# Modulated attention-convolution block, then a gated block with gathered expert rows

A Trainium2 kernel in raw Bass, and a series of changes to it. Each change is traced through the code, then its result is given.

The kernel records instructions into five queues (`pe`, `dv`, `ac`, `po`, `sp`); each `do` adds one to its queue's semaphore and returns a token, and later instructions wait on tokens, so order across engines comes only from semaphore waits. Weights stream through the eight-slot `ring`; most are split into high and low parts in `WR`, and are multiplied with split activations in `HR` or `AR` by three matmuls per block into rotating PSUM banks. `WF`, `HF` and `AA` are float32 tensors allocated over the same bytes after `WR`, `HR` and `AR` are given back. The first half is feed-forward, attention plus convolution, and feed-forward; the second is a gated block. The last stage computes queries, picks 128 indices per token, gathers rows of `"pu"` and `"pv"` into freed buffers, and accumulates weighted rows in PSUM before storing `yN`.

## The inputs

The reference program's inputs, by name, type and shape:

~~~text
x: float32 [1, 256, 1024]
c: float32 [1, 1024]
ctx: float32 [1, 256, 1024]
c_ctx: float32 [1024]
w_ada: float32 [1, 1024, 9216]
b_ada: float32 [1, 9216]
norm_ffn1: float32 [1, 1024]
w_ffn1_in: float32 [1, 1024, 5632]
w_ffn1_out: float32 [1, 2816, 1024]
norm_mix: float32 [1, 1024]
w_mix_in: float32 [1, 1024, 2304]
q_norm: float32 [1, 64]
k_norm: float32 [1, 64]
conv_w: float32 [1, 3, 512]
attn_out_norm: float32 [1, 512]
conv_out_norm: float32 [1, 512]
w_mix_out: float32 [1, 1024, 1024]
norm_ffn2: float32 [1, 1024]
w_ffn2_in: float32 [1, 1024, 5632]
w_ffn2_out: float32 [1, 2816, 1024]
final_norm: float32 [1024]
positions_2: int32 [1, 256]
norm1_g_2: float32 [1, 1024]
w_in_2: float32 [1, 1024, 4164]
v_norm_g_2: float32 [1, 512]
v_norm_b_2: float32 [1, 512]
spatial_w_2: float32 [1, 4, 128, 128]
spatial_b_2: float32 [1, 4, 128]
kv_norm_g_2: float32 [1, 256]
w_uk_2: float32 [1, 256, 128]
w_uv_2: float32 [1, 256, 128]
q_norm_g_2: float32 [1, 128]
k_norm_g_2: float32 [1, 128]
w_a_out_2: float32 [1, 512, 1024]
w_b_out_2: float32 [1, 512, 1024]
w_o_2: float32 [1, 1024, 1024]
norm2_g_2: float32 [1, 1024]
peer_wq_2: float32 [1, 1024, 2048]
peer_subkeys_2: float32 [1, 8, 2, 128, 128]
peer_u_2: float32 [1, 16384, 1024]
peer_v_2: float32 [1, 16384, 1024]
~~~

## The kernel

This version passes the check below. Parts that the changes do not touch are left out, as marked.

~~~python
from contextlib import ExitStack
import numpy as np
import concourse.bass as bass
from concourse import mybir
F32 = mybir.dt.float32
U32 = mybir.dt.uint32
I32 = mybir.dt.int32
ALU = mybir.AluOpType
ACT = mybir.ActivationFunctionType
AX = mybir.AxisListType.X
EPS = 1e-6
BIG = 1e30
NS = 8
NSP = 4
AHEAD = 3
FR = mybir.dt.float32r
CV = {}
CVN = 0
for _n, _w in [("c2", 16), ("b_ada", 72), ("g_ffn1", 8), ("g_mix", 8), ("g_ffn2", 8), ("g_fin", 8),
               ("g_n1", 8), ("g_n2", 8), ("qn", 1), ("kn", 1), ("conv", 12), ("aon", 4), ("con", 4),
               ("kvn", 2), ("qn2", 1), ("kn2", 1)]:
    CV[_n] = (CVN, CVN + _w)
    CVN += _w
KC = {}
KCN = 0
# ... lines 26 to 29 left out
class Queue:
    def __init__(self, sem):
        self.sem, self.count, self.items, self.seen = sem, 0, [], {}
    def wait(self, *tokens):
        for t in tokens:
            if t is None:
                continue
            if isinstance(t, list):
                self.wait(*t)
                continue
            sem, value = t
            if self.seen.get(sem.name, 0) >= value:
                continue
            self.seen[sem.name] = value
            self.items.append(lambda e, s=sem, v=value: e.wait_ge(s, v))
    def do(self, fn, *tokens):
        self.wait(*tokens)
        self.count += 1
        self.items.append(lambda e: fn(e).then_inc(self.sem, 1))
        return (self.sem, self.count)
    def quiet(self, fn, *tokens):
        self.wait(*tokens)
        self.items.append(fn)
    def dma(self, dst, src, sem, *tokens):
        self.wait(*tokens)
        self.items.append(lambda e: e.dma_start(dst, src).then_inc(sem, 16))
    def run(self, eng):
        for f in self.items:
            f(eng)
def program(nc, T, out, dbg=None):
    ctx = ExitStack()
    with ctx:
        def sb(name, shape, dt=F32):
            return ctx.enter_context(nc.sbuf_tensor(name, shape, dt))
        def sem(name):
            return ctx.enter_context(nc.semaphore(name))
        pe, dv, ac, po, sp = (Queue(sem("q_" + n)) for n in ("pe", "dve", "act", "pool", "sp"))
        psum = [ctx.enter_context(nc.psum_tensor(f"ps{i}", [128, 512], F32)) for i in range(8)]
        ring = sb("ring", [128, NS, 1024])
        with ExitStack() as once:
            WR, HR, AR = (once.enter_context(nc.sbuf_tensor(n, [128, w], FR))
                          for n, w in (("WR", 8192), ("HR", 8192), ("AR", 11264)))
        WF, HF, AA = (sb(n, [128, w]) for n, w in (("WF", 8192), ("HF", 8192), ("AF", 11264)))
        WS = WR[:, :].rearrange("p (s h c) -> p s h c", s=NSP, h=2)
        Hs = HR[:, :].rearrange("p (h k t) -> p h k t", h=2, k=8)
        XT = sb("XT", [128, 8, 512])
        AB = sb("AB", [128, 6144])
        F = sb("F", [128, 3, 512])
# ... lines 78 to 81 left out
        M = sb("M", [128, 72, 2])
# ... lines 83 to 87 left out
        def C(n):
            return cv[:, CV[n][0]:CV[n][1]]
        def K(n):
            return kc[:, KC[n][0]:KC[n][1]]
# ... lines 92 to 94 left out
        def bank():
            while True:
                b = turn[1][turn[0] % len(turn[1])]
                turn[0] += 1
                if b not in held:
                    return b
# ... lines 101 to 104 left out
        hooks = []
        def fetch(src, n_cols, *first):
            n = len(raw_free)
            dst = ring[:, n % NS, 0:n_cols]
            sp.dma(dst, src, s_w[n % NS], raw_free[n - NS] if n >= NS else None, *first)
            raw_free.append(None)
            return dst, (s_w[n % NS], 16 * (n // NS + 1)), n
        def load(src, nk, nc_):
            dst, t, n = fetch(src, nk * nc_)
            return dst.rearrange("p (k c) -> p k c", k=nk), t, n
        def load_split(src, nk, nc_):
            cols = nk * nc_
            dst, (ws, wv), n = fetch(src, cols)
# ... lines 118 to 124 left out
            gone = ws_free[m - NSP] if m >= NSP else None
            at[0].append(lambda e: e.wait_ge(ws, wv))
            if gone:
                at[0].append(lambda e: e.wait_ge(*gone))
            at[0].append(lambda e: e.copy(hi, dst).then_inc(s_hi, 1))
            at[1].append(lambda e: e.wait_ge(s_hi, m + 1))
            at[1].append(lambda e: e.tensor_tensor(lo, dst, hi.bitcast(F32), ALU.subtract).then_inc(s_lo, 1))
            raw_free[n] = (s_lo, m + 1)
            ws_free.append(None)
            return [v.rearrange("p (k c) -> p k c", k=nk) for v in (hi, lo)], (s_lo, m + 1), m
        def mm3(o, l, r, first, last, *tokens, mark=False):
            for i, (a, b_) in enumerate(((0, 0), (0, 1), (1, 0))):
                f = (lambda e, i=i, a=a, b_=b_: e.matmul(o, l[a], r[b_], start=(first and i == 0),
# ... lines 138 to 141 left out
        def group(o, pairs, *tokens):
            n = len(pairs)
            for i, (l, r) in enumerate(pairs):
                f = (lambda e, l=l, r=r, i=i: e.matmul(o, l, r, start=(i == 0), stop=(i == n - 1)))
                if i == n - 1:
                    t = pe.do(f, *tokens)
                else:
                    pe.quiet(f, *tokens)
            return t
        def group3(o, ls, rs, *tokens):
# ... lines 152 to 154 left out
            return t
        def parts(dst, src, *tokens):
            t = dv.do(lambda e: e.tensor_copy(dst[0], src), *tokens)
            return dv.do(lambda e: e.tensor_tensor(dst[1], src, dst[0].bitcast(F32), ALU.subtract), t)
        def Hp(k, a, b_):
            return (Hs[:, 0, k, a:b_], Hs[:, 1, k, a:b_])
        s_c = sem("s_c")
# ... lines 162 to 181 left out
        def ada_tiles(n):
            for _ in range(n):
                i = ada[0]
                if i == 72:
                    return
                ada[0] += 1
                idx, j = divmod(i, 8)
                b = 6 + idx % 2
                w, tw, s = load(T["w_ada"][i], 8, 128)
                t = group(psum[b][:, 2 * j:2 * j + 2], [(w[:, k, :], scv[:, k, :]) for k in range(8)],
                          tw, t_sc, free[b])
                raw_free[s] = t
                if j == 7:
                    bb = C("b_ada")[:, 8 * idx:8 * idx + 8].unsqueeze(2).broadcast_to([128, 8, 2])
                    m_tok[idx] = free[b] = dv.do(lambda e, b=b, idx=idx, bb=bb: e.tensor_tensor(
                        M[:, 8 * idx:8 * idx + 8, :], psum[b][:, 0:16].rearrange("p (k s) -> p k s", s=2),
                        bb, ALU.add), t, c_in)
# ... lines 199 to 207 left out
        class Squares:
# ... lines 209 to 211 left out
            def add(self, src, tok_, scale=1.0):
                q, w = half(nsq, self.N)
                buf = sqf[:, 256 * q:256 * (q + w)]
                ta = ac.do(lambda e: e.activation(buf, src, ACT.Square, scale=scale), tok_, sqt[q:q + w], c_in)
                self.flush()
                self.late = [(q, w, buf, ta)]
# ... lines 218 to 226 left out
            def root(self, inv, mul=None):
                self.flush()
                assert self.i == self.n
                held.discard(self.b)
                q, w = half(nR, self.N)
                r = Rf[:, 256 * q:256 * (q + w)]
                src = psum[self.b][:, 0:self.N]
                if mul is None:
                    t1 = dv.do(lambda e: e.tensor_scalar(r, src, inv, EPS, ALU.mult, ALU.add), self.t)
                    free[self.b] = t1
                else:
                    t1 = dv.do(lambda e: e.scalar_tensor_tensor(out=r, in0=src, scalar=inv, in1=mul[0],
                                                                op0=ALU.mult, op1=ALU.mult), self.t, mul[1])
                    free[self.b] = t1
                    t1 = dv.do(lambda e: e.tensor_scalar(r, r, EPS, None, ALU.add), t1)
                t2 = dv.do(lambda e: e.reciprocal(r, r), t1)
                t3 = ac.do(lambda e: e.activation(r, r, ACT.Sqrt), t2)
                return r, t3
        def rms(srcs, N, inv, toks, lhs="ones"):
            a = Squares(N, len(srcs), lhs)
            for s, t in zip(srcs, toks):
# ... lines 248 to 250 left out
        nf = [0]
        def modulated(gain, ishift, N, toks, ht_free, root=None):
            for i in (ishift, ishift + 1):
                while i not in m_tok:
                    ada_tiles(1)
            sh, scl = M[:, 8 * ishift:8 * ishift + 8, :], M[:, 8 * ishift + 8:8 * ishift + 16, :]
            tc = dv.do(lambda e: e.scalar_tensor_tensor(
                out=co[:, :, :], in0=scl, scalar=1.0,
                in1=C(gain).unsqueeze(2).broadcast_to([128, 8, 2]), op0=ALU.add, op1=ALU.mult),
                m_tok[ishift + 1], m_tok[ishift], c_in)
            r, tr = root() if root else rms([XT[:, k, 0:N] for k in range(8)], N, 1.0 / 1024, toks)
            done, late = [], None
            def rest(k, f, td):
                done.append(parts(Hp(k, 0, N), F[:, f, 0:N], td, ht_free))
                ft[f] = done[-1]
            for k in range(8):
                f = nf[0] % 3
                nf[0] += 1
                for s in range(N // 256):
                    a = slice(256 * s, 256 * s + 256)
                    td = dv.do(lambda e, k=k, s=s, a=a, f=f: e.scalar_tensor_tensor(
                        out=F[:, f, a], in0=XT[:, k, a], scalar=co[:, k, s:s + 1], in1=r[:, a],
                        op0=ALU.mult, op1=ALU.mult), tc, tr, toks[k], ft[f])
                    td = ac.do(lambda e, k=k, s=s, a=a, f=f: e.activation(
                        F[:, f, a], F[:, f, a], ACT.Identity, bias=sh[:, k, s:s + 1]), td)
                if late:
                    rest(*late)
                late = (k, f, td)
            rest(*late)
            return done
        def scaled(gain, srcs, N, toks, rr, dst, *ws):
            r, tr = rr
            return [dv.do(lambda e, k=k: e.scalar_tensor_tensor(
                out=dst(k), in0=srcs[k], scalar=C(gain)[:, k:k + 1], in1=r, op0=ALU.mult, op1=ALU.mult),
                tr, toks[k], *ws) for k in range(len(srcs))]
        def plain(gain, srcs, N, toks, inv, dst, *ws, lhs="ones"):
            return scaled(gain, srcs, N, toks, rms(srcs, N, inv, toks, lhs), dst, *ws)
        def scaled_parts(gain, srcs, N, toks, rr, dst, *ws):
            r, tr = rr
            done = []
            for k in range(len(srcs)):
                f = nf[0] % 3
                nf[0] += 1
                td = dv.do(lambda e, k=k, f=f: e.scalar_tensor_tensor(
                    out=F[:, f, 0:N], in0=srcs[k], scalar=C(gain)[:, k:k + 1], in1=r, op0=ALU.mult,
                    op1=ALU.mult), tr, toks[k], ft[f])
                done.append(parts(dst(k), F[:, f, 0:N], td, *ws))
                ft[f] = done[-1]
            return done
        def project(wsrc, rhs, N, toks, *ws):
            b = bank()
            nk = len(rhs)
# ... lines 303 to 313 left out
        sgt = [None, None]
        def ffn(win, wout, N, gain, im, toks, act_free, ht_free, more=(0, 0), root=None, after=None):
            h = modulated(gain, im, N, toks, ht_free, root)
            rounds = [range(0, 22)] if N == 256 else [range(0, 11), range(11, 22)]
            nj = len(rounds[0])
            Ar = AR[:, :].rearrange("p (h k t) -> p h k t", h=2, k=nj)
            tm, new = None, [None] * 8
            for rn, js in enumerate(rounds):
                at = []
                for i, j in enumerate(js):
                    b1, t1 = project(T[win][j], [Hp(k, 0, N) for k in range(8)], N, h)
                    b2, t2 = project(T[win][22 + j], [Hp(k, 0, N) for k in range(8)], N, h)
                    q = j % 2
                    ta = ac.do(lambda e, q=q, b1=b1: e.activation(sg[:, q, 0:N], psum[b1][:, 0:N], ACT.Silu),
                               t1, sgt[q])
                    free[b1] = ta
                    td = dv.do(lambda e, q=q, b2=b2: e.tensor_tensor(
                        sg[:, q, 0:N], sg[:, q, 0:N], psum[b2][:, 0:N], ALU.mult), ta, t2)
                    free[b2] = td
                    sgt[q] = td = parts((Ar[:, 0, i, :], Ar[:, 1, i, :]), sg[:, q, 0:N], td, act_free)
                    at.append(td)
                    ada_tiles(more[0])
                while im + 2 not in m_tok:
                    ada_tiles(1)
                if tm is None:
                    tm = dv.do(lambda e: e.tensor_scalar(m2h[:, :, :], M[:, 8 * im + 16:8 * im + 24, :], 0.5, None,
                                                         ALU.mult), m_tok[im + 2])
                for d in range(8):
                    b, t = project(T[wout][d][:, 128 * js[0]:128 * js[0] + 128 * nj],
                                   [(Ar[:, 0, k, :], Ar[:, 1, k, :]) for k in range(nj)], N, at)
                    for s in range(N // 256):
                        a = slice(256 * s, 256 * s + 256)
                        td = dv.do(lambda e, d=d, s=s, a=a, b=b: e.scalar_tensor_tensor(
                            out=XT[:, d, a], in0=psum[b][:, a], scalar=m2h[:, d, s:s + 1], in1=XT[:, d, a],
                            op0=ALU.mult, op1=ALU.add), t, tm, new[d])
                    free[b] = td
                    new[d] = td
                    ada_tiles(more[1])
                    if after and rn == len(rounds) - 1:
                        after(d, td)
                act_free = t
            return new, t
        def copy_out(eng, dst, b, src, *tokens):
            if eng is ac:
                t = ac.do(lambda e: e.copy(dst, src), *tokens)
            else:
                t = dv.do(lambda e: e.tensor_copy(dst, src), *tokens)
            free[b] = t
            return t
        dumps = []
        def dump(name, ap, *toks):
            if dbg is not None and name in dbg:
                dumps.append((dbg[name], ap))
                s = sem("dbg_" + name)
                po.dma(dbg[name], ap, s, *toks)
                for q_ in (dv, ac):
                    q_.wait((s, 16))
        s_x = sem("s_x")
        sp.dma(XT[:, :, :], T["xT"], s_x)
        x_in = (s_x, 16)
        acc = []
        def follow(N, n_acc=1):
            def f(d, td):
                if d == 0:
                    acc[:] = [Squares(N, 8) for _ in range(n_acc)]
                acc[0].add(XT[:, d, 0:N], td)
                if n_acc == 2:
                    acc[1].add(XT[:, d, 0:N], td, scale=C("g_fin")[:, d:d + 1])
            return f
        x, t_pe = ffn("f1i", "f1o", 512, "g_ffn1", 0, [x_in] * 8, None, None, more=(1, 1), after=follow(512))
        dump("x1", XT[:, :, :], x)
        h = modulated("g_mix", 3, 512, x, t_pe, root=lambda: acc[0].root(1.0 / 1024))
        todo = []
        def fill(n=1):
            for _ in range(n):
                if todo:
                    todo.pop(0)()
        def together(*gens, each=1):
            gens = list(gens)
            while gens:
                for g in list(gens):
                    try:
                        next(g)
                    except StopIteration:
                        gens.remove(g)
                fill(each)
        qT = AA[:, 0:1024].rearrange("p (j t) -> p j t", j=4)
        kT = AA[:, 1024:2048].rearrange("p (j t) -> p j t", j=2)
        vN = AA[:, 2048:2560].rearrange("p (j d) -> p j d", j=4)
        gb = AA[:, 2560:3584].rearrange("p (j t) -> p j t", j=4)
        gc = AA[:, 3584:4608].rearrange("p (j t) -> p j t", j=4)
        pz = AA[:, 4608:4608 + 4 * 258].rearrange("p (j t) -> p j t", j=4)
        cs = AA[:, 5640:6664].rearrange("p (j t) -> p j t", j=4)
        aT = AA[:, 6664:7688].rearrange("p (j t) -> p j t", j=4)
        tmp_at = [AA[:, 7688:8200].rearrange("p (j t) -> p j t", j=2)]
        Pb = AA[:, 8200:10248].rearrange("p (j s) -> p j s", j=4)
        PT = AB[:, 0:2048].rearrange("p (j k q) -> p j k q", j=2, k=2 * 2)
        def MX(k):
            return Hp(k, 256, 512)
        aa_free = t_pe
        tok = {}
        H256 = [Hp(k, 0, 256) for k in range(8)]
        H512 = [Hp(k, 0, 512) for k in range(8)]
        def natural(src, dst, ntok, h):
            (wh, wl), tw, m = load_split(src, 8, 128)
            b = bank()
            for i in range(ntok):
                t = group3(psum[b][:, 128 * i:128 * i + 128],
                           [Hp(k, 128 * i, 128 * i + 128) for k in range(8)],
                           [(wh[:, k, :], wl[:, k, :]) for k in range(8)], tw, free[b], h)
            ws_free[m] = t
            return b, t
        for j in range(4):
            b, t = project(T["mi"][j], H256, 256, h)
            tok["q", j] = copy_out(ac, qT[:, j, :], b, psum[b][:, 0:256], t, aa_free)
        for j in range(2):
            b, t = project(T["mi"][4 + j], H512, 512, h)
            tok["k", j] = copy_out(ac, kT[:, j, :], b, psum[b][:, :], t, aa_free)
        b, t = natural(T["mi"][6], None, 4, h)
        tok["v"] = copy_out(ac, vN.rearrange("p j d -> p (j d)"), b, psum[b][:, :], t, aa_free)
        hx_free = t
        tz = po.do(lambda e: e.memset(AA[:, 4608:4608 + 4 * 258], 0.0), aa_free)
        def conv_tile(j, which):
            def f():
                b, t = project(T["mi"][7 + j + 4 * which], H256, 256, h)
                tok["ht"] = t
                if which == 0:
                    tok["gb", j] = copy_out(ac, gb[:, j, :], b, psum[b][:, 0:256], t, aa_free)
                elif which == 1:
                    tok["gc", j] = copy_out(ac, gc[:, j, :], b, psum[b][:, 0:256], t, aa_free)
                else:
                    free[b] = tok["p", j] = dv.do(lambda e: e.tensor_tensor(
                        pz[:, j, 1:257], gc[:, j, :], psum[b][:, 0:256], ALU.mult), t, tok["gc", j], tz)
            return f
        for j in range(4):
            for which in (1, 2, 0):
                todo.append(conv_tile(j, which))
            todo.append(lambda: ada_tiles(2))
            todo.append(lambda: ada_tiles(2))
        def rope(dst, src, tin, perm, cos, sin, ti, *ws):
            b = bank()
            tmp = tmp_at[0]
            tp = pe.do(lambda e: e.matmul(psum[b][:, 0:256], K(perm), src, start=True, stop=True), tin, free[b])
            t1 = dv.do(lambda e: e.tensor_tensor(tmp[:, ti, :], psum[b][:, 0:256], sin, ALU.mult), tp, *ws)
            free[b] = t1
            t2 = dv.do(lambda e: e.tensor_tensor(dst, src, cos, ALU.mult), tp, t1)
            return dv.do(lambda e: e.tensor_tensor(dst, dst, tmp[:, ti, :], ALU.add), t2)
        def head_norm(key, X, gain, N, inv, lhs, rot, ti):
            a = Squares(N, 1, lhs)
            a.add(X, tok[key])
            yield
            rr = a.root(inv)
            yield
            (t,) = scaled(gain, [X], N, [tok[key]], rr, lambda k: X)
            yield
            X_ = X[:, 0:256]
            tok[key] = rope(X_, X_, t, *rot, ti)
# ... lines 471 to 473 left out
        together(head_norm(("q", 1), qT[:, 1, :], "qn", 256, 1.0 / 64, "blk", rot1, 0),
                 head_norm(("k", 1), kT[:, 1, :], "kn", 512, 1.0 / 64, "blk", rot1, 1))
        def softmax_rows(Sap, Pap, n, scale, *toks):
            c = 4 * (n % 8)
            m, nm, su, ri = (small[:, c + i:c + i + 1] for i in range(4))
            t1 = dv.do(lambda e: e.reduce_max(m, Sap, AX), *toks)
            t2 = dv.do(lambda e: e.tensor_scalar(nm, m, -scale, None, ALU.mult), t1)
            t3 = ac.do(lambda e: e.activation(Pap, Sap, ACT.Exp, bias=nm, scale=scale, accum_out=su), t2, *toks)
# ... lines 482 to 487 left out
        def attention(heads, score, nk, P_, PT_, values, finish):
            items = [(hd, i) for hd in heads for i in range(2)]
            state = {}
            def front(n):
                hd, i = items[n]
                q = n_sm[0] % 4
                state[n] = (q, score(hd, i, P_[:, q, :], n_sm[0], p_use[q]))
                n_sm[0] += 1
            def back(n):
                hd, i = items[n]
                q, tp = state[n]
                b = bank()
                for k in range(nk):
                    t = pe.do(lambda e, k=k: e.transpose(
                        psum[b][:, 128 * k:128 * k + 128], P_[:, q, 128 * k:128 * k + 128], K("ident")),
                        tp, free[b])
                p_use[q] = t
                state["c", hd, i] = copy_out(
                    ac, PT_[:, hd % 2, :, 128 * i:128 * i + 128], b,
                    psum[b][:, 0:128 * nk].rearrange("p (k q) -> p k q", k=nk), t, pt_use[hd % 2])
            def pv(hd):
                pt_use[hd % 2] = values(hd, [state["c", hd, 0], state["c", hd, 1]])
                finish(hd, pt_use[hd % 2])
            N_ = len(items)
            for n in range(N_ + 3):
                if n < N_:
                    front(n)
                if 2 <= n < N_ + 2:
                    back(n - 2)
                if n >= 4 and n % 2 == 0:
                    pv(items[n - 4][0])
                if n == N_ + 2 and N_ % 2 == 0:
                    pass
                yield
        def score1(hd, i, P_, n, pu):
            o, j, kv = 64 * (hd % 2), hd // 2, hd // 4
            b = bank()
            t = pe.do(lambda e: e.matmul(
                psum[b][:, :], qT[o:o + 64, j, 128 * i:128 * i + 128], kT[o:o + 64, kv, :],
                start=True, stop=True), tok["q", j], tok["k", kv], free[b])
            tp, rd = softmax_rows(psum[b][:, :], P_, n, 0.125, t, pu, aa_free)
            free[b] = rd
            return tp
        bo = [None]
        def values1(hd, ts):
            o, kv = 64 * (hd % 2), hd // 4
            if hd % 2 == 0:
                bo[0] = bank()
                held.add(bo[0])
            b = bo[0]
            return group(psum[b][o:o + 64, 0:256],
                         [(vN[:, k, 64 * kv:64 * kv + 64], PT[:, hd % 2, k, :]) for k in range(4)],
                         ts, tok["v"], free[b])
        def finish1(hd, t):
            if hd % 2:
                b = bo[0]
                held.discard(b)
                tok["a", hd // 2] = copy_out(ac, aT[:, hd // 2, :], b, psum[b][:, 0:256], t)
        together(attention([0, 1, 2, 3], score1, 4, Pb, PT, values1, finish1),
                 head_norm(("q", 2), qT[:, 2, :], "qn", 256, 1.0 / 64, "blk", rot1, 0),
                 head_norm(("q", 3), qT[:, 3, :], "qn", 256, 1.0 / 64, "blk", rot1, 1))
        cvw = C("conv")
        def conv(j):
            t = dv.do(lambda e: e.tensor_scalar(cs[:, j, :], pz[:, j, 0:256], cvw[:, 3 * j:3 * j + 1], None,
                                                ALU.mult), tok["p", j])
            yield
# ... lines 554 to 561 left out
        def convs():
            for j in range(4):
                while ("gb", j) not in tok:
                    fill(1)
                yield from conv(j)
# ... lines 567 to 578 left out
        ca = scaled_parts("aon", [aT[:, j, :] for j in range(4)], 256, [tok["a", j] for j in range(4)], r1,
                          lambda k: MX(k), hx_free)
        while 5 not in m_tok:
            ada_tiles(1)
        nx = []
        fol = follow(256)
        for d in range(8):
            b, t = project(T["mo"][d], [MX(4 + k) for k in range(4)] + [MX(k) for k in range(4)], 256, cb + ca)
            free[b] = td = dv.do(lambda e, d=d, b=b: e.scalar_tensor_tensor(
                out=XT[:, d, 0:256], in0=psum[b][:, 0:256], scalar=M[:, 40 + d, 0:1], in1=XT[:, d, 0:256],
                op0=ALU.mult, op1=ALU.add), t, m_tok[5])
            nx.append(td)
            fol(d, td)
            ada_tiles(1)
        dump("x2", XT[:, :, :], nx)
        x, t_pe = ffn("f2i", "f2o", 256, "g_ffn2", 6, nx, t, tok["ht"], more=(1, 1),
                      root=lambda: acc[0].root(1.0 / 1024), after=follow(256, 2))
        assert ada[0] == 72
        turn[1] = [0, 1, 2, 3, 4, 5, 6, 7]
        ra = acc[0].root(1.0 / 1024)
        rsq = F[:, 0, 0:256]
        t = dv.do(lambda e: e.tensor_tensor(rsq, ra[0], ra[0], ALU.mult), ra[1], ft[0])
        rb = acc[1].root(1.0 / 1024, (rsq, t))
        ft[0] = t
        xs = [XT[:, k, 0:256] for k in range(8)]
        x = scaled("g_fin", xs, 256, x, ra, lambda k: XT[:, k, 0:256])
        nf[0] = 0
        ft[0] = x[7]
        dump("x3", XT[:, :, :], x)
        h = scaled_parts("g_n1", xs, 256, x, rb, lambda k: Hp(k, 0, 256), t_pe)
        uT = AA[:, 0:1024].rearrange("p (j t) -> p j t", j=4)
        vA = AA[:, 1024:2048].rearrange("p (c d) -> p c d", c=2)
        q2 = AA[:, 2048:3072].rearrange("p (j t) -> p j t", j=4)
        ck = AA[:, 3072:3584].rearrange("p (j t) -> p j t", j=2)
        qi = AA[:, 3584:4096].rearrange("p (j t) -> p j t", j=2)
        ki = AA[:, 4096:4352]
        k2 = AA[:, 4352:4608]
        v2 = AA[:, 4608:4864].rearrange("p (j d) -> p j d", j=2)
        wi = AA[:, 4864:4872].rearrange("p (t h) -> p t h", t=2)
        relu = AA[:, 4872:5384].rearrange("p (j t) -> p j t", j=2)
        scr = AA[:, 5384:5896].rearrange("p (i s) -> p i s", i=2)
        wk = AA[:, 5896:6408].rearrange("p (i s) -> p i s", i=2)
        sel = AA[:, 6408:6920].rearrange("p (i s) -> p i s", i=2)
        tmp_at[0] = AA[:, 6920:7432].rearrange("p (j t) -> p j t", j=2)
        mx = AA[:, 7432:7560].rearrange("p (i s) -> p i s", i=2)
        onesr = AA[:, 7560:7816]
        P2 = AA[:, 7816:8840].rearrange("p (i s) -> p i s", i=4)
        PT2 = AB[:, 0:1024].rearrange("p (j k q) -> p j k q", j=2, k=2)
        rt = AB[:, 2048:3328].rearrange("p (j t) -> p j t", j=5)
        ang = AB[:, 3584:3840]
        posf = AB[:, 3840:4096]
        gt = sgx = XT[:, :, 256:512]
        ya_p = [(Hs[:, 0, k, 256:512], Hs[:, 1, k, 256:512]) for k in range(4)]
        yb_p = [(Hs[:, 0, 4 + k, 256:512], Hs[:, 1, 4 + k, 256:512]) for k in range(4)]
        aa_free = t_pe
        st = small[:, 32:48]
        TWO_PI = 2 * np.pi
# ... lines 636 to 638 left out
        MAGIC = 12582912.0
        PI_ = 3.1415925
# ... lines 641 to 661 left out
            def f():
                b, t = project(T["w2"][n], H256, 256, h)
                tok["ht"] = t
                if func is None:
                    tok[key] = copy_out(ac, dst, b, psum[b][:, 0:256], t, aa_free)
                else:
                    tok[key] = free[b] = ac.do(lambda e: e.activation(dst, psum[b][:, 0:256], func), t, aa_free,
                                               nx[7])
            return f
        def vtile(j):
            def f():
                b, t = natural(T["w2"][9 + j], None, 2, h)
                tok["ht"] = t
                tok["vA", j] = free[b] = ac.do(lambda e: e.activation(
                    vA[:, :, 128 * j:128 * j + 128], psum[b][:, 0:256].rearrange("p (c d) -> p c d", c=2),
                    ACT.Gelu_apprx_tanh), t, aa_free)
# ... lines 678 to 838 left out
        mgp = AR[:, 0:4096].rearrange("p (h j t) -> p h j t", h=2, j=8)
        tm = []
        for d in range(8):
            b1, t1 = project(T["wa"][d], ya_p, 256, tya)
# ... lines 843 to 849 left out
            t1 = dv.do(lambda e, f=f: e.tensor_tensor(F[:, f, 0:256], F[:, f, 0:256], F[:, f, 256:512], ALU.add),
                       t1, t2)
            ft[f] = t1 = parts((mgp[:, 0, d, :], mgp[:, 1, d, :]), F[:, f, 0:256], t1, tyb, tya[0], pt_use)
            tm.append(t1)
        x2 = []
        fol = follow(256)
        for d in range(8):
            b, t = project(T["wo"][d], [(mgp[:, 0, k, :], mgp[:, 1, k, :]) for k in range(8)], 256, tm)
            free[b] = td = dv.do(lambda e, d=d, b=b: e.tensor_tensor(
                XT[:, d, 0:256], XT[:, d, 0:256], psum[b][:, 0:256], ALU.add), t, x)
            x2.append(td)
            fol(d, td)
        wo_done = t
        dump("h1", XT[:, :, :], x2)
        ht_used = tok["ht"]
        skw = XT[:, :, 256:512].rearrange("p k (a n) -> p k a n", a=2)
        s_k = sem("s_k")
        sp.dma(skw, T["sk"], s_k, tm)
        hN = AA[:, 0:2048].rearrange("p (t d) -> p t d", t=2)
        yN = AA[:, 2048:4096].rearrange("p (t d) -> p t d", t=2)
        hF = AA[:, 4096:6144].rearrange("p (k t) -> p k t", k=8)
        r, tr = acc[0].root(1.0 / 1024)
        Hq = HR[:, 0:4096].rearrange("p (h k t) -> p h k t", h=2, k=8)
        H256 = [(Hq[:, 0, k, :], Hq[:, 1, k, :]) for k in range(8)]
        h, hf = [], []
        for k in range(8):
            t = dv.do(lambda e, k=k: e.scalar_tensor_tensor(
                out=hF[:, k, :], in0=xs[k], scalar=C("g_n2")[:, k:k + 1], in1=r, op0=ALU.mult, op1=ALU.mult),
                tr, x2[k], tyb, tya[0])
            hf.append(t)
            h.append(parts(H256[k], hF[:, k, :], t, ht_used, tm))
        turn[1] = [0, 1, 2, 3]
        turn[0] = 0
        def turned(dst, srcs, toks, t_, half):
            def f():
                b = bank()
                for k in range(4):
                    kk = 4 * half + k
                    t = pe.do(lambda e, k=k, kk=kk: e.transpose(
                        psum[b][:, 128 * k:128 * k + 128], srcs[kk][:, 128 * t_:128 * t_ + 128], K("ident")),
                        toks[kk], free[b])
                tok["n", dst is hN, t_, half] = copy_out(
                    ac, dst[:, t_, 512 * half:512 * half + 512], b, psum[b][:, :], t, wo_done)
            return f
        hFs = [hF[:, k, :] for k in range(8)]
        qp = AB[:, 0:4096].rearrange("p (j t) -> p j t", j=16)
        idx = AB[:, 4096:4352].bitcast(U32).rearrange("p (a b) -> p a b", a=2)
        gate = AB[:, 4352:4608].rearrange("p (a b) -> p a b", a=2)
        av = AB[:, 4608:4864].rearrange("p (a b) -> p a b", a=2)
        D = F[:, :, :].rearrange("p a b -> p (a b)")[:, 0:1024].rearrange("p (s c) -> p s c", s=8)
# ... lines 900 to 923 left out
        nsub = [0]
        def queries(hd):
            for j in (2 * hd, 2 * hd + 1):
                b, t = project(T["wq"][j], H256, 256, h)
                tok["qp", j] = copy_out(ac, qp[:, j, :], b, psum[b][:, 0:256], t, ties, c2_in, tya[0])
            tok["wq"] = t
        def route(t_, hd):
            if ("qp", 2 * hd) not in tok:
                queries(hd)
# ... lines 933 to 983 left out
            tg[t_, hd] = dv.do(lambda e: e.tensor_scalar(gg, gg, ri, None, ALU.mult), t)
        def run(g):
            for _ in g:
                pass
        queries(0)
        for t_, half_ in ((0, 0), (0, 1)):
            turned(hN, hFs, hf, t_, half_)()
        late = [turned(yN, xs, x2, t_, half_) for t_ in range(2) for half_ in range(2)]
        early = [turned(hN, hFs, hf, 1, half_) for half_ in range(2)]
        first = route(0, 0)
        next(first)
        for hd in range(1, 8):
            queries(hd)
            next(first, None)
        tok["wq_all"] = [tok["wq"], (s_lo, len(hooks)), (s_hi, len(hooks))]
        for f in early + late:
            f()
        hf_free = [tok["n", True, 1, 0], tok["n", True, 1, 1]]
        work = [first] + [route(t_, hd) for t_ in range(2) for hd in range(8)][1:]
        def more_work():
            while work:
                try:
                    next(work[0])
                    return
                except StopIteration:
                    work.pop(0)
        gbuf = [(AA[:, 6144:7168], ties), (AA[:, 7168:8192], ties),
                (AA[:, 4096:5120], [ties, hf_free, h]), (AA[:, 5120:6144], [ties, hf_free, h])]
        gbuf += [(HF[:, 4096 + 1024 * i:5120 + 1024 * i], [tm, x2]) for i in range(4)]
        gbuf += [(sg[:, :, :].rearrange("p a b -> p (a b)"), [tm, sgt]), (sqf[:, :], [x2, h, tr]), (Rf[:, :], h)]
        NE = len(gbuf)
        gbuf += [(ring[:, i, :], "wq") for i in range(NS)]
        gbuf += [(r_[:, 1024 * i:1024 * i + 1024], "wq") for r_, n in ((WF, 8), (HF, 4)) for i in range(n)]
        NB = len(gbuf)
        s_g = [sem(f"g{i}") for i in range(NB)]
        g_use = {}
        order = list(range(NB))
        def gather(tab, t_, k):
            n = order.pop(0)
            buf, start = gbuf[n]
            cnt, before = g_use.get(n, (0, None))
            po.wait(tok["wq_all"] if start == "wq" else start, before, tok["idx", t_, k // 16])
            po.items.append(lambda e: e.indirect_dma_start(
                buf, None, T[tab], bass.IndirectOffsetOnAxis(ap=idx[:, t_, k:k + 1], axis=0)
            ).then_inc(s_g[n], 16))
            g_use[n] = (cnt + 1, "due")
            return buf, (s_g[n], 16 * (cnt + 1)), n
        def let_go(n, t):
            g_use[n] = (g_use[n][0], t)
            order.append(n)
        d_use = [None] * 8
        nd = [0]
        def second(p):
            (t_, k0, nk), tgl, vs = p
            w_ = av[:, t_, k0:k0 + nk]
            t = dv.do(lambda e: e.tensor_tensor(w_, w_, gate[:, t_, k0:k0 + nk], ALU.mult), tgl, tg[t_, k0 // 16])
            ab = 6 - 2 * t_
            for k in range(nk):
                g_, ta, n = vs[k]
                q = nd[0] % 8
# ... lines 1044 to 1047 left out
                for half_ in range(2):
                    f = (lambda e, q=q, g_=g_, half_=half_, first=first, last=last: e.matmul(
                        psum[ab + half_][:, :], D[:, q, :], g_[:, 512 * half_:512 * half_ + 512], start=first,
                        stop=last))
                    if half_:
                        tp = pe.do(f, td, ta, free[ab], free[ab + 1])
                    else:
                        pe.quiet(f, td, ta, free[ab], free[ab + 1])
                d_use[q] = tp
                let_go(n, tp)
            return tp
        s_out = sem("s_out")
        def finish(t_, t):
            ab = 6 - 2 * t_
            for half_ in range(2):
                a = slice(512 * half_, 512 * half_ + 512)
                t1 = dv.do(lambda e, a=a, half_=half_: e.tensor_tensor(
                    yN[:, t_, a], yN[:, t_, a], psum[ab + half_][:, :], ALU.add), t, tok["n", False, t_, half_])
                sp.dma(out[128 * t_:128 * t_ + 128, a], yN[:, t_, a], s_out, t1)
        pend = None
        n = 0
        while n < 256:
            t_, k0 = divmod(n, 128)
            while ("idx", t_, k0 // 16) not in tok:
                more_work()
            nk = 1 if n < 4 else 4
            n += nk
            us = [gather("pu", t_, k0 + k) for k in range(nk)]
            vs = [gather("pv", t_, k0 + k) for k in range(nk)]
            for k in range(nk):
                g_, ta, nb = us[k]
                t = dv.do(lambda e, k=k, g_=g_, t_=t_, k0=k0: e.tensor_tensor_reduce(
                    g_, g_, hN[:, t_, :], 1.0, 0.0, ALU.mult, ALU.add, av[:, t_, k0 + k:k0 + k + 1]),
                    ta, tok["n", True, t_, 0], tok["n", True, t_, 1])
                let_go(nb, t)
            if pend is not None:
                tp = second(pend)
                if pend[0][1] + pend[0][2] == 128:
                    finish(pend[0][0], tp)
            tgl = ac.do(lambda e, t_=t_, k0=k0, nk=nk: e.activation(
                av[:, t_, k0:k0 + nk], av[:, t_, k0:k0 + nk], ACT.Gelu_apprx_tanh), t)
            pend = ((t_, k0, nk), tgl, vs)
            more_work()
        finish(1, second(pend))
        dump("idx", idx, tg[1, 7])
        dump("gate", gate, tg[1, 7])
        sp.wait((s_out, 64))
        block = ctx.enter_context(nc.Block())
        @block.tensor
        def _(e):
            pe.run(e)
        @block.vector
        def _(e):
            dv.run(e)
        @block.scalar
        def _(e):
            ac.run(e)
# ... lines 1105 to 1110 left out
def constants():
    f = np.float32
    k = np.zeros((128, KCN), f)
    def put(n, a):
        k[:, KC[n][0]:KC[n][1]] = a
# ... lines 1116 to 1154 left out
    return k
def tiles(w, nc=128):
    kk, n = w.shape
    return np.ascontiguousarray(
        w.reshape(kk // 128, 128, n // nc, nc).transpose(2, 1, 0, 3).reshape(n // nc, 128, -1))
def layout(i):
# ... lines 1161 to 1163 left out
    mi, w2 = i["w_mix_in"][0], i["w_in_2"][0]
    mi = np.concatenate([mi[:, 0:512], mi[:, 512:576], mi[:, 512:576], mi[:, 576:640], mi[:, 576:640],
                         mi[:, 640:]], 1)
    w2r = np.concatenate([w2[:, 1792:2048], w2[:, 2048:2112], w2[:, 2048:2112], w2[:, 1536:1792],
                          w2[:, 1024:1536], w2[:, 512:1024], w2[:, 0:512], w2[:, 2116:4164]], 1)
    c2 = np.stack([cols(i["c"][0]), cols(i["c_ctx"])], 2).reshape(128, 16)
    cw = i["conv_w"][0].reshape(3, 4, 128).transpose(2, 1, 0).reshape(128, 12)
    vec = {
# ... lines 1172 to 1174 left out
        "qn": np.tile(i["q_norm"][0], 2)[:, None], "kn": np.tile(i["k_norm"][0], 2)[:, None],
        "conv": cw, "aon": cols(i["attn_out_norm"][0]), "con": cols(i["conv_out_norm"][0]),
        "kvn": cols(i["kv_norm_g_2"][0]), "qn2": cols(i["q_norm_g_2"][0]), "kn2": cols(i["k_norm_g_2"][0]),
    }
    cvec = np.concatenate([vec[n] for n in CV], 1)
    xc = np.concatenate([i["x"][0], i["ctx"][0]], 0).T.reshape(8, 128, 512).transpose(1, 0, 2)
    sk = i["peer_subkeys_2"][0].reshape(16, 128, 128).transpose(2, 0, 1)
    return {
        "cvec": cvec, "kcst": constants(), "xT": xc,
        "vg": i["v_norm_g_2"][0], "vb": i["v_norm_b_2"][0], "bs": i["spatial_b_2"][0].reshape(512),
        "wsp": i["spatial_w_2"][0].transpose(2, 0, 1).reshape(128, 512),
        "pos": i["positions_2"][0],
        "w_ada": tiles(i["w_ada"][0]), "f1i": tiles(i["w_ffn1_in"][0]), "f1o": tiles(i["w_ffn1_out"][0]),
        "mi": tiles(mi), "mo": tiles(np.concatenate([i["w_mix_out"][0][512:], i["w_mix_out"][0][:512]])),
        "f2i": tiles(i["w_ffn2_in"][0]), "f2o": tiles(i["w_ffn2_out"][0]),
        "w2": tiles(w2r), "w2w": tiles(w2[:, 2112:2116], 4)[0],
        "wuk": tiles(i["w_uk_2"][0]), "wuv": tiles(i["w_uv_2"][0]),
        "wa": tiles(i["w_a_out_2"][0]), "wb": tiles(i["w_b_out_2"][0]), "wo": tiles(i["w_o_2"][0]),
        "wq": tiles(i["peer_wq_2"][0]),
        "sk": sk.reshape(128, 8, 2, 128),
        "pu": i["peer_u_2"][0], "pv": i["peer_v_2"][0],
    }
DBG = {}
def kernel(**inputs):
# ... lines 1199 to 1203 left out
    for name, a in lay.items():
        a = np.ascontiguousarray(a)
        arrays[f"in_{name}"] = a
        T[name] = nc.dram_tensor(f"in_{name}", a.shape, mybir.dt.from_np(a.dtype), kind="ExternalInput").ap()
    out = nc.dram_tensor("out_0", (256, 1024), F32, kind="ExternalOutput").ap()
    dbg = {n: nc.dram_tensor("dbg_" + n, s, d, kind="ExternalOutput").ap() for n, (s, d) in DBG.items()}
    program(nc, T, out, dbg)
    r = _run(nc, [arrays], core_ids=[0])
    return r.results[0]["out_0"].reshape(1, 256, 1024)
~~~

## The check

Each version is built for the chip and then run in the instruction-level simulator with its race detector on. The run must end, and the outputs must be finite and agree with the reference within bounds. A version can fail by a data race (a PSUM bank conflict among them), a semaphore race, a deadlock, NaN or inf, wrong values, a read of memory that it has not written, or a refusal by the build. The simulator fills memory that was never written with NaN and refuses most reads of bytes that still belong to an earlier tile.

## Change 1, to the kernel above

~~~diff
--- before.py
+++ after.py
@@ -869,15 +869,13 @@
         yN = AA[:, 2048:4096].rearrange("p (t d) -> p t d", t=2)
         hF = AA[:, 4096:6144].rearrange("p (k t) -> p k t", k=8)
         r, tr = acc[0].root(1.0 / 1024)
-        Hq = HR[:, 0:4096].rearrange("p (h k t) -> p h k t", h=2, k=8)
-        H256 = [(Hq[:, 0, k, :], Hq[:, 1, k, :]) for k in range(8)]
         h, hf = [], []
         for k in range(8):
             t = dv.do(lambda e, k=k: e.scalar_tensor_tensor(
                 out=hF[:, k, :], in0=xs[k], scalar=C("g_n2")[:, k:k + 1], in1=r, op0=ALU.mult, op1=ALU.mult),
                 tr, x2[k], tyb, tya[0])
             hf.append(t)
-            h.append(parts(H256[k], hF[:, k, :], t, ht_used, tm))
+            h.append(parts(Hp(k, 0, 256), hF[:, k, :], t, ht_used))
         turn[1] = [0, 1, 2, 3]
         turn[0] = 0
         def turned(dst, srcs, toks, t_, half):
@@ -1009,11 +1007,8 @@
                     work.pop(0)
         gbuf = [(AA[:, 6144:7168], ties), (AA[:, 7168:8192], ties),
                 (AA[:, 4096:5120], [ties, hf_free, h]), (AA[:, 5120:6144], [ties, hf_free, h])]
-        gbuf += [(HF[:, 4096 + 1024 * i:5120 + 1024 * i], [tm, x2]) for i in range(4)]
-        gbuf += [(sg[:, :, :].rearrange("p a b -> p (a b)"), [tm, sgt]), (sqf[:, :], [x2, h, tr]), (Rf[:, :], h)]
-        NE = len(gbuf)
         gbuf += [(ring[:, i, :], "wq") for i in range(NS)]
-        gbuf += [(r_[:, 1024 * i:1024 * i + 1024], "wq") for r_, n in ((WF, 8), (HF, 4)) for i in range(n)]
+        gbuf += [(r_[:, 1024 * i:1024 * i + 1024], "wq") for r_ in (WF, HF) for i in range(8)]
         NB = len(gbuf)
         s_g = [sem(f"g{i}") for i in range(NB)]
         g_use = {}
@@ -1070,7 +1065,9 @@
             t_, k0 = divmod(n, 128)
             while ("idx", t_, k0 // 16) not in tok:
                 more_work()
-            nk = 1 if n < 4 else 4
+            if "wq_all" not in tok and ("qp", 15) in tok:
+                tok["wq_all"] = [tok["wq"], (s_lo, len(hooks)), (s_hi, len(hooks))]
+            nk = min(4, 16 - k0 % 16) if "wq_all" in tok else 1
             n += nk
             us = [gather("pu", t_, k0 + k) for k in range(nk)]
             vs = [gather("pv", t_, k0 + k) for k in range(nk)]
~~~

The change writes the last normalized activations to `Hp(k, 0, 256)` without waiting on `tm`, drops seven early gather buffers, gives all of `HF` the `"wq"` start and sets a new batch size `nk`. Two things are to be checked: whether `ht_used` follows every earlier read of the rewritten `HR` columns, and whether `tok["wq_all"]` follows the last read of each `HF` slot a gather overwrites.

`ht_used` is `tok["ht"]`, the PE token that the `"w2"` tiles store. `Hp(k, 0, 256)` is columns 512k to 512k+255 of each 4096-column half of `HR`; `ya_p` and `yb_p` lie in columns 256 to 511 of each block, and `"wo"` reads `mgp` in `AR`. `parts` also waits on `t`, which waits on `x2[k]`, and that DVE instruction waited on a `"wo"` projection. The Trainium skill's TensorE page states that matmuls complete in program order, so every earlier `HR` read is over before the write. `queries` reads `H256`, now the earlier list of the same `Hp(k, 0, 256)`.

`tok["wq_all"]` is set after `queries(0)` to `queries(7)`, so `tok["wq"]` belongs to the sixteenth `T["wq"]` projection, the last reader of `HR`. All eight `HF` slots wait for it.

Since the key is already present, `nk` is 4 from `k0` = 0, and each batch stays inside one group of 16. Four pending `pv` buffers plus eight new ones make 12 of `NB` = 28.

Verdict: it passes the check.

Result: the version passed the check.

## Change 2, on top of change 1

~~~diff
--- before.py
+++ after.py
@@ -366,7 +366,7 @@
                 dumps.append((dbg[name], ap))
                 s = sem("dbg_" + name)
                 po.dma(dbg[name], ap, s, *toks)
-                for q_ in (dv, ac):
+                for q_ in (pe, dv, ac, po, sp):
                     q_.wait((s, 16))
         s_x = sem("s_x")
         sp.dma(XT[:, :, :], T["xT"], s_x)
@@ -988,16 +988,12 @@
             turned(hN, hFs, hf, t_, half_)()
         late = [turned(yN, xs, x2, t_, half_) for t_ in range(2) for half_ in range(2)]
         early = [turned(hN, hFs, hf, 1, half_) for half_ in range(2)]
-        first = route(0, 0)
-        next(first)
-        for hd in range(1, 8):
-            queries(hd)
-            next(first, None)
-        tok["wq_all"] = [tok["wq"], (s_lo, len(hooks)), (s_hi, len(hooks))]
+        queries(1)
+        run(route(0, 0))
         for f in early + late:
             f()
         hf_free = [tok["n", True, 1, 0], tok["n", True, 1, 1]]
-        work = [first] + [route(t_, hd) for t_ in range(2) for hd in range(8)][1:]
+        work = [route(t_, hd) for t_ in range(2) for hd in range(8)][1:]
         def more_work():
             while work:
                 try:
@@ -1012,9 +1008,13 @@
         NB = len(gbuf)
         s_g = [sem(f"g{i}") for i in range(NB)]
         g_use = {}
-        order = list(range(NB))
+        order = []
+        ready = [4]
         def gather(tab, t_, k):
-            n = order.pop(0)
+            if ready[0] == 4 and "wq_all" in tok:
+                ready[0] = NB
+                order[:] = list(range(4, NB)) + order
+            n = order.pop(0) if order else len(g_use)
             buf, start = gbuf[n]
             cnt, before = g_use.get(n, (0, None))
             po.wait(tok["wq_all"] if start == "wq" else start, before, tok["idx", t_, k // 16])
@@ -1182,7 +1182,7 @@
         "wsp": i["spatial_w_2"][0].transpose(2, 0, 1).reshape(128, 512),
         "pos": i["positions_2"][0],
         "w_ada": tiles(i["w_ada"][0]), "f1i": tiles(i["w_ffn1_in"][0]), "f1o": tiles(i["w_ffn1_out"][0]),
-        "mi": tiles(mi), "mo": tiles(np.concatenate([i["w_mix_out"][0][512:], i["w_mix_out"][0][:512]])),
+        "mi": tiles(mi), "mo": tiles(i["w_mix_out"][0]),
         "f2i": tiles(i["w_ffn2_in"][0]), "f2o": tiles(i["w_ffn2_out"][0]),
         "w2": tiles(w2r), "w2w": tiles(w2[:, 2112:2116], 4)[0],
         "wuk": tiles(i["w_uk_2"][0]), "wuv": tiles(i["w_uv_2"][0]),
~~~

The change defers most `queries` calls into `route`, hands out gather slots lazily, widens the dump waits and passes `w_mix_out` to `"mo"` unpermuted. Two things are to be checked: whether the row order of `"mo"` matches the order of the `MX` operands in its `project` call, and whether `gather` takes only slots 0 to 3 until `tok["wq_all"]` covers the last query.

`scaled_parts("aon", ...)` writes the `aT` tiles to `MX(k)`, so `MX(0)` to `MX(3)` hold the attention half. The projection's operands are `[MX(4 + k) for k in range(4)] + [MX(k) for k in range(4)]`: contraction blocks 0 to 3 take the other half and blocks 4 to 7 take attention. `tiles` keeps row order, so weight block k holds rows 128k to 128k+127 of its argument. The version it starts from put rows 512 onward first, which paired rows 0 to 511 of `w_mix_out` with attention. Now rows 0 to 511 multiply `MX(4)` to `MX(7)`, and rows 512 to 1023 multiply attention.

`nk` is 1 until `tok["wq_all"]` is set, and until then the passes cycle through slots 0, 1 and 2 only. That place holds. The dump waits queue nothing, because `DBG = {}`.

Both halves have 512 rows, so shapes fit and the projection reads the same written bytes. All eight `"mo"` tiles add a wrong product to `XT`, and every later stage computes from it.

Verdict: it gives wrong values.

Result: the version gave wrong values.

~~~text
output 0 (1, 256, 1024): relative error 1.122e+00 (under 2e-2 is asked for); farthest at (0, 105, 957): 66.39881134033203 for -113.79747772216797
~~~

## Change 3, on top of change 1

~~~diff
--- before.py
+++ after.py
@@ -365,9 +365,8 @@
             if dbg is not None and name in dbg:
                 dumps.append((dbg[name], ap))
                 s = sem("dbg_" + name)
-                po.dma(dbg[name], ap, s, *toks)
-                for q_ in (dv, ac):
-                    q_.wait((s, 16))
+                sp.dma(dbg[name], ap, s, *toks)
+                dumps[-1] = (s, 16)
         s_x = sem("s_x")
         sp.dma(XT[:, :, :], T["xT"], s_x)
         x_in = (s_x, 16)
@@ -381,7 +380,6 @@
                     acc[1].add(XT[:, d, 0:N], td, scale=C("g_fin")[:, d:d + 1])
             return f
         x, t_pe = ffn("f1i", "f1o", 512, "g_ffn1", 0, [x_in] * 8, None, None, more=(1, 1), after=follow(512))
-        dump("x1", XT[:, :, :], x)
         h = modulated("g_mix", 3, 512, x, t_pe, root=lambda: acc[0].root(1.0 / 1024))
         todo = []
         def fill(n=1):
@@ -405,7 +403,7 @@
         pz = AA[:, 4608:4608 + 4 * 258].rearrange("p (j t) -> p j t", j=4)
         cs = AA[:, 5640:6664].rearrange("p (j t) -> p j t", j=4)
         aT = AA[:, 6664:7688].rearrange("p (j t) -> p j t", j=4)
-        tmp_at = [AA[:, 7688:8200].rearrange("p (j t) -> p j t", j=2)]
+        tmp = AA[:, 7688:8200].rearrange("p (j t) -> p j t", j=2)
         Pb = AA[:, 8200:10248].rearrange("p (j s) -> p j s", j=4)
         PT = AB[:, 0:2048].rearrange("p (j k q) -> p j k q", j=2, k=2 * 2)
         def MX(k):
@@ -452,7 +450,6 @@
             todo.append(lambda: ada_tiles(2))
         def rope(dst, src, tin, perm, cos, sin, ti, *ws):
             b = bank()
-            tmp = tmp_at[0]
             tp = pe.do(lambda e: e.matmul(psum[b][:, 0:256], K(perm), src, start=True, stop=True), tin, free[b])
             t1 = dv.do(lambda e: e.tensor_tensor(tmp[:, ti, :], psum[b][:, 0:256], sin, ALU.mult), tp, *ws)
             free[b] = t1
@@ -590,7 +587,6 @@
             nx.append(td)
             fol(d, td)
             ada_tiles(1)
-        dump("x2", XT[:, :, :], nx)
         x, t_pe = ffn("f2i", "f2o", 256, "g_ffn2", 6, nx, t, tok["ht"], more=(1, 1),
                       root=lambda: acc[0].root(1.0 / 1024), after=follow(256, 2))
         assert ada[0] == 72
@@ -604,7 +600,6 @@
         x = scaled("g_fin", xs, 256, x, ra, lambda k: XT[:, k, 0:256])
         nf[0] = 0
         ft[0] = x[7]
-        dump("x3", XT[:, :, :], x)
         h = scaled_parts("g_n1", xs, 256, x, rb, lambda k: Hp(k, 0, 256), t_pe)
         uT = AA[:, 0:1024].rearrange("p (j t) -> p j t", j=4)
         vA = AA[:, 1024:2048].rearrange("p (c d) -> p c d", c=2)
@@ -619,7 +614,7 @@
         scr = AA[:, 5384:5896].rearrange("p (i s) -> p i s", i=2)
         wk = AA[:, 5896:6408].rearrange("p (i s) -> p i s", i=2)
         sel = AA[:, 6408:6920].rearrange("p (i s) -> p i s", i=2)
-        tmp_at[0] = AA[:, 6920:7432].rearrange("p (j t) -> p j t", j=2)
+        tmp = AA[:, 6920:7432].rearrange("p (j t) -> p j t", j=2)
         mx = AA[:, 7432:7560].rearrange("p (i s) -> p i s", i=2)
         onesr = AA[:, 7560:7816]
         P2 = AA[:, 7816:8840].rearrange("p (i s) -> p i s", i=4)
@@ -860,7 +855,6 @@
             x2.append(td)
             fol(d, td)
         wo_done = t
-        dump("h1", XT[:, :, :], x2)
         ht_used = tok["ht"]
         skw = XT[:, :, 256:512].rearrange("p k (a n) -> p k a n", a=2)
         s_k = sem("s_k")
@@ -988,16 +982,12 @@
             turned(hN, hFs, hf, t_, half_)()
         late = [turned(yN, xs, x2, t_, half_) for t_ in range(2) for half_ in range(2)]
         early = [turned(hN, hFs, hf, 1, half_) for half_ in range(2)]
-        first = route(0, 0)
-        next(first)
-        for hd in range(1, 8):
-            queries(hd)
-            next(first, None)
-        tok["wq_all"] = [tok["wq"], (s_lo, len(hooks)), (s_hi, len(hooks))]
+        queries(1)
+        run(route(0, 0))
         for f in early + late:
             f()
         hf_free = [tok["n", True, 1, 0], tok["n", True, 1, 1]]
-        work = [first] + [route(t_, hd) for t_ in range(2) for hd in range(8)][1:]
+        work = [route(t_, hd) for t_ in range(2) for hd in range(8)][1:]
         def more_work():
             while work:
                 try:
@@ -1012,9 +1002,13 @@
         NB = len(gbuf)
         s_g = [sem(f"g{i}") for i in range(NB)]
         g_use = {}
-        order = list(range(NB))
+        order = []
+        ready = [4]
         def gather(tab, t_, k):
-            n = order.pop(0)
+            if ready[0] == 4 and "wq_all" in tok:
+                ready[0] = NB
+                order[:] = list(range(4, NB)) + order
+            n = order.pop(0) if order else len(g_use)
             buf, start = gbuf[n]
             cnt, before = g_use.get(n, (0, None))
             po.wait(tok["wq_all"] if start == "wq" else start, before, tok["idx", t_, k // 16])
~~~

The change replaces `tmp_at` by a variable `tmp`, removes four dumps, moves `dump` to `sp`, defers most `queries` calls and hands out gather slots lazily. Two things are to be checked: whether the `AA` region `tmp` names when `rope`'s lambdas run holds no live data, such as `aT`, and whether `gather` takes only slots 0 to 3 until `tok["wq_all"]` is set.

`rope`'s lambdas run in `dv.run(e)`, after `tmp` was rebound to `AA[:, 6920:7432]`. In the first phase `ti` 0 is thus `aT[:, 1, :]` and `ti` 1 is `aT[:, 2, :]`. The generators for `("q", 2)` and `("q", 3)` reach `rope` at their fourth `next`, in the round of `front(3)`. `finish1` for head 3 writes `aT[:, 1, :]` at `n` = 10; `aT[:, 2, :]` belongs to heads 4 and 5, outside this call. Before the copy, ACT's `Exp` for items 4 to 7 waited on DVE tokens `t2` counted after both rope adds. The Trainium skill's PSUM page states that VectorE's queue is strict FIFO, so the scratch is dead by then. In the second phase the columns lie between `sel` and `mx`.

Until `("qp", 15)` is in `tok`, `nk` is 1. Pass one takes slots 0 and 1, pass two reuses 0 and takes 2, and each later pass starts with two released slots in `order`. Once `tok["wq_all"]` covers `queries(7)`, 24 slots join, against 12 in use.

Verdict: it passes the check.

Result: the version passed the check.
